# A change to a kernel

A Trainium2 kernel in raw Bass. Each change is traced through the code before it is run; then its result is given, and at the end why.

## The inputs

From the reference program:

~~~python
D_MODEL = 1024
BATCH = 1
SEQ = 256
DEPTH = 1
SSD_INNER = 2 * D_MODEL
SSD_HEAD_DIM = 64
SSD_HEADS = SSD_INNER // SSD_HEAD_DIM
SSD_GROUPS = 8
SSD_HEADS_PER_GROUP = SSD_HEADS // SSD_GROUPS
SSD_STATE = 128
SSD_CONV = 4
SSD_CHUNK = 128
SSD_CONV_DIM = SSD_INNER + 2 * SSD_GROUPS * SSD_STATE
SC_WIDTH = D_MODEL
SC_KERNEL = 3
N_EXPERTS = 64
TOP_K = 8
N_EXPERT_GROUPS = 8
TOPK_EXPERT_GROUPS = 4
D_EXPERT = 256
ROUTED_SCALE = 2.5
MOE_BLOCK = 128
LN_EPS = 1e-5
RMS_EPS = 1e-5
ALPHA = (2.0 * DEPTH) ** 0.25
BETA = (8.0 * DEPTH) ** -0.25
_IN_SIZES = (SSD_INNER, SSD_CONV_DIM, SSD_HEADS, SC_WIDTH, SC_WIDTH, SC_WIDTH, D_MODEL, D_MODEL)
IN_COLS = int(sum(_IN_SIZES))
IN_SPLITS = [int(v) for v in np.cumsum(_IN_SIZES)[:-1]]
DEPTH_2 = 2
HEAD_DIM = 64
FOX_HEADS = 8
FOX_WIDTH = FOX_HEADS * HEAD_DIM
POOL_GROUPS = 4
POOL_WINDOWS = (2, 4, 8, 16)
POOL_WIDTH = D_MODEL - FOX_WIDTH
POOL_GROUP_DIM = POOL_WIDTH // POOL_GROUPS
Q_BLOCK = 128
DECAY_LORA = 64
def setup_inputs(seed=0):
    out = dict(first_inputs(seed))
    for name, value in second_inputs(seed + 1).items():
        if name != "x":
            out[name + "_2"] = value
    return out
def setup_inputs(seed=0):
    import zlib
    import numpy as np
    out = dict(_drawn_inputs(seed))
    spreads = {}
    factors = {'ssd_conv_b': 8.0,
     'ssd_D': 7.569,
     'ssd_norm_w': 2.861,
     'hy_q_gain_2': 4.024,
     'hy_k_gain_2': 4.089,
     'rw_k_k_2': 6.462,
     'rw_ln_b_2': 6.932}
    for name, (base, spread) in spreads.items():
        noise = np.random.default_rng([zlib.crc32(name.encode()), seed]).standard_normal(out[name].shape)
        drawn = base * np.exp(spread * noise) if base else spread * noise
        out[name] = __import__('jax').numpy.asarray(drawn.astype(out[name].dtype))
    for name, factor in factors.items():
        out[name] = (out[name] * factor).astype(out[name].dtype)
    return out
~~~

## The kernel

This version passes the check below. Parts that the changes do not touch are left out, as marked.

~~~python
from contextlib import ExitStack
import concourse.bass as bass
from concourse import mybir
F32 = mybir.dt.float32
F32R = mybir.dt.float32r
I32 = mybir.dt.int32
ALU = mybir.AluOpType
ACT = mybir.ActivationFunctionType
AX_X = mybir.AxisListType.X
P = 128
T = 256
NT = T // P
D = 1024
KC = D // P
INNER = 2 * D
HEADS = 32
GROUPS = 8
HPG = HEADS // GROUPS
# ... lines 19 to 21 left out
EXPERTS = 64
EGROUPS = 8
# ... lines 24 to 30 left out
CH = 64
# ... lines 32 to 36 left out
SLOTS = 6
TW = 2048
BANKS = 8
# ... lines 40 to 51 stand in the diff
               ("yoT", 4), ("rw_o", 4), ("f1T", 4)]
# ... lines 53 to 63 left out
TILES = starts(TILE_STAGES)
UNITS = starts(UNIT_STAGES)
# ... lines 66 to 73 left out
FIRST_STEP = starts([(name, n) for name, n, _ in KINDS])
FIRST_UNIT = starts([(name, n * share) for name, n, share in KINDS])
STEPS, W_UNITS, OVER = FIRST_STEP["end"], FIRST_UNIT["end"], FIRST_UNIT["end"] - EXPERTS
# ... lines 77 to 92 left out
    return [s for s in range(SETS, W_UNITS) if STEP_OF[s - SETS] == i]
def last_step(w):
    return max(STEP_OF[s] for s in range(w, W_UNITS, SETS))
def moe_units():
    order = [("x", 0, 0), ("x", 0, 1)]
    for i in range(STEPS):
        order.append(("gu", i, 0))
        if i:
            order += [("y", i - 1, 0), ("y", i - 1, 1)]
        if i + 1 < STEPS:
# ... lines 103 to 106 left out
MOE = moe_units()
MOE_BANKS = 4
def mu(kind, i, n=0):
    return MOE[kind, i, n]
def rwkv_units():
    order = []
    def units(kind, q, n=1):
        order.extend((kind, q, i) for i in range(n))
# ... lines 115 to 167 left out
ROUTE = starts([("iota", P), ("row", 16), ("part", 1)])
# ... lines 169 to 171 left out
CONST = starts(CONST_COLS)
N_CONST = CONST["end"]
# ... lines 174 to 176 left out
def build(nc, a, out, dbg=None):
    with ExitStack() as ctx:
        ring_at = (nc.sbuf_base + 31) // 32 * 32
        ring = ctx.enter_context(nc.sbuf_tensor("ring", [P, SLOTS, TW], F32))
        ring_lo = nc.alloc_sbuf_tensor_at("ring_lo", [P, SLOTS, TW], F32R, offset=ring_at)
        arena_at = (nc.sbuf_base + 31) // 32 * 32
        arena = ctx.enter_context(nc.sbuf_tensor("arena", [P, 16 * TW], F32))
# ... lines 184 to 197 stand in the diff
            if name not in sems:
                sems[name] = ctx.enter_context(nc.semaphore(name))
            return sems[name]
        def buf(i, n=1):
            return arena[:, i * TW:(i + n) * TW]
# ... lines 203 to 212 left out
        def spread(ap, n):
            return ap.unsqueeze(2).to_broadcast([ap.shape[0], ap.shape[1], n])
        def rows(ap, n):
            return ap.unsqueeze(1).to_broadcast([ap.shape[0], n, ap.shape[1]])
# ... lines 217 to 222 left out
        ident, le, gt, ones = const("ident"), const("le"), const("gt"), const("ones")
# ... lines 224 to 232 left out
        def pb(stage, i):
            return ps[:, bank(stage, i), :]
        def claim(pe, stage, i):
            if use(stage, i):
                pe.wait_ge(sem(f"ps_read{bank(stage, i)}"), use(stage, i))
        def filled(mm, stage, i):
# ... lines 239 to 244 stand in the diff
            eng.wait_ge(sem(f"ps_read{bank(stage, i)}"), use(stage, i) + 1)
# ... lines 246 to 250 left out
        def units_in_bank(n, b):
            return (n - b + BANKS - 1) // BANKS
        def slot(stage, i):
            return (TILES[stage] + i) % SLOTS
        def loaded(pe, stage, i, rounds=0):
            pe.wait_ge(sem(f"w_loaded{slot(stage, i)}"), ((TILES[stage] + i) // SLOTS + 1 + rounds) * 16)
        def used(mm, stage, i):
            mm.then_inc(sem(f"w_used{slot(stage, i)}"), 1)
        def splits(stage, i, rounds=0):
# ... lines 260 to 266 left out
        class Steps:
# ... lines 268 to 274 left out
            def read(self, ins, stage, i):
                ins.then_inc(sem(f"ps_read{bank(stage, i)}"), 1)
                self.eng.wait_ge(sem(f"ps_read{bank(stage, i)}"), use(stage, i) + 1)
        for s in range(SLOTS):
            sem(f"w_loaded{s}")
            sem(f"w_used{s}")
# ... lines 281 to 285 left out
        hT = feat(buf(4))
# ... lines 287 to 292 stand in the diff
        xsF = feat(buf(7, 2))
# ... lines 294 to 296 left out
        b14, b15 = buf(14), buf(15)
# ... lines 298 to 314 left out
        def flat(ap):
            return ap.rearrange("p t e -> p (t e)")
        def pairs_of(ap):
            return ap.rearrange("p (t e) -> p t e", t=NT)
# ... lines 319 to 325 stand in the diff
                              ("total", 2), ("unused", STEPS)])
# ... lines 327 to 329 left out
        key_gate, pair_no, slot_no = routing("key_gate", 16), routing("pair_no", 16), routing("slot_no", 16)
        key_int, pair_int = routing("key_int", 16).bitcast(I32), routing("pair_int", 16).bitcast(I32)
        group_sums, rank, top = routing("group_sums", 16), routing("rank", 16), pairs_of(routing("top", 16))
        total, unused = routing("total", 2), routing("unused", STEPS)
        token_mark = rbuf(6).rearrange("p (q n) -> p q n", n=P)
        row_mark = rbuf(3)[:, 0:16 * STEPS].rearrange("p (q n) -> p q n", q=16)
        gate_mark = rbuf(13)[:, 0:32 * STEPS].rearrange("p (q v n) -> p q v n", q=16, v=2)
        gate_hi = rbuf(13)[:, 32 * STEPS:32 * STEPS + 16]
        same_pair = buf(0)[:, 0:16 * STEPS].rearrange("p (q n) -> p q n", q=16)
        by_expert = buf(0)[0:EXPERTS, D:2 * D]
        cnt, order, part_a, part_b, base, cap, excess, extra, moved, number = (by_expert[:, i:i + 1] for i in range(10))
        larger, equal_before = by_expert[:, 64:128], by_expert[:, 128:192]
        ranked, owned, steps_over = by_expert[:, 192:256], by_expert[:, 256:256 + OVER], by_expert[:, 300:308]
        diagonals = by_expert[:, 320:512].rearrange("p (v e) -> p v e", v=3)
        route = buf(1)[:, D + 256:D + 256 + ROUTE["end"]]
        table = buf(1)[:, D + 512:2 * D]
# ... lines 346 to 364 stand in the diff
        h2_rows = nc.dram_tensor("h2_rows", (T, D), F32).ap()
        hid = buf(5)[:, 0:512].rearrange("p (t n) -> p t n", t=NT)
        sg = buf(5)[:, 512:1024].rearrange("p (t n) -> p t n", t=NT)
        hidT_hi, hidT_lo = (rbuf(5)[:, o:o + 512].rearrange("p (t n) -> p t n", t=NT) for o in (1024, 1536))
        hT_hi, hT_lo = feat(rbuf(4)), feat(rbuf(13))
# ... lines 370 to 448 left out
        def _(pool):
# ... lines 450 to 460 left out
            pool.dma_start(route, a["route"]).then_inc(sem("params1_in"), 16)
            def rest_of_tiles(stage, n, first=0):
                for i in range(first, n):
                    s = slot(stage, i)
                    pool.wait_ge(sem(f"w_hi{s}"), splits(stage, i))
                    pool.tensor_tensor(ring_lo[:, s, :], ring[:, s, :], hi_of(stage, i).bitcast(F32),
                                       ALU.subtract).then_inc(sem(f"w_split{s}"), 1)
# ... lines 468 to 506 left out
            row(buf(7), a["ln1"]).then_inc(sem("ln_in"), 16)
# ... lines 508 to 515 left out
            def gate_up(s):
                pool.indirect_dma_start(gu_w[s % SETS], None, a["moe_gu"], rows_at(s), bounds_check=EXPERTS * P - 1,
                                        oob_is_err=False).then_inc(sem(f"gu_in{s % SETS}"), 16)
            def down(s):
# ... lines 520 to 541 stand in the diff
            gather(2)
            gate_up(4)
# ... lines 544 to 557 left out
            row(buf(0), a["ln2"]).then_inc(sem("ln_in"), 16)
            pool.wait_ge(sem("combined"), STEPS)
            pool.dma_start(b15[:, 768:1024], a["f_w"]).then_inc(sem("hy_params_in"), 16)
            row(b15[:, 64:200], a["rows2"]).then_inc(sem("hy_params_in"), 16)
            pool.dma_start(b15[:, 256:768], a["pool_w"]).then_inc(sem("hy_params_in"), 16)
            pool.dma_start(b14, a["bands"]).then_inc(sem("hy_params_in"), 16)
            all_read(pool, "hy_out", 4)
            pool.dma_start(buf(0, 2)[:, 0:KC * 288], a["lora1"]).then_inc(sem("lora_in"), 16)
# ... lines 566 to 595 left out
        def _(pe):
            late = []
            def carry(mm):
                if late:
                    mm.then_inc(sem(late.pop(0)), 1)
                return mm
            def used_late(stage, i):
                late.append(f"w_used{slot(stage, i)}")
            def split(stage, i, rounds=0):
                pe.wait_ge(sem(f"w_split{slot(stage, i)}"), splits(stage, i, rounds))
            def three(dst, lhs, stage, tile, cols, start, stop):
                hi, lo = lhs
                w, rest = hi_of(stage, tile)[:, cols], ring_lo[:, slot(stage, tile), cols]
                head = pe.matmul(dst, hi, w, start=start, stop=False, skip_group_check=True)
                pe.matmul(dst, hi, rest, start=False, stop=False, skip_group_check=True)
                return head, pe.matmul(dst, lo, w, start=False, stop=stop, skip_group_check=True)
# ... lines 612 to 652 left out
            def small_product(stage, unit, dst, pairs):
                claim(pe, stage, unit)
                for n, (lhs, rhs) in enumerate(pairs):
                    mm = pe.matmul(dst, lhs, rhs, start=(n == 0), stop=(n == len(pairs) - 1))
                    if n == 0 and len(pairs) > 1:
                        carry(mm)
                filled(mm, stage, unit)
# ... lines 660 to 699 left out
            def tokens(t):
# ... lines 701 to 707 stand in the diff
                        if turned and k % 2 == 0:
                            was_read(pe, turned, k // 2)
                        tile = gate_up_tile(j, k // 4)
                        if t == 0 and k % 4 == 0:
                            split(stage, tile, rounds)
                        head, mm = three(ps[:, 5 - t, :], (hT_hi[:, k, tokens(t)], hT_lo[:, k, tokens(t)]),
                                         stage, tile, slice((k % 4) * 512, (k % 4 + 1) * 512), k == 0, k == KC - 1)
                        if k == 0:
# ... lines 716 to 723 stand in the diff
                def turn_hidden(e, t, warm):
                    pe.wait_ge(sem(f"hid{t}"), before + e + 1)
# ... lines 726 to 732 left out
                def down(e, tile, rounds, t, first, last):
# ... lines 734 to 736 left out
                    for f in range(2):
                        for half in range(2):
                            fs = slice(f * P, (f + 1) * P)
                            head, mm = three(ps[:, 2 * t + half, :], (hidT_hi[:, t, fs], hidT_lo[:, t, fs]), stage, tile,
# ... lines 741 to 747 left out
                def step(e, j, rounds=0, first=False, second=False):
                    warm = not first or before > 0
                    gate_up(e, j, rounds, 0, warm, turned=first and TURNED[stage])
                    if not first:
                        turn_hidden(e - 1, 1, warm)
                        down(e - 1, down_tile(j - 1), rounds, 0, second, False)
                    gate_up(e, j, rounds, 1, warm)
                    turn_hidden(e, 0, warm)
# ... lines 756 to 773 stand in the diff
                    step(e, e, first=(e == 0), second=(e == 1))
# ... lines 775 to 778 left out
                    step(e, e)
# ... lines 780 to 785 stand in the diff
                    if t:
                        carry(pe.matmul(dst, ones, picked[:, 0, :], start=True, stop=False, skip_group_check=True))
                    pe.matmul(dst, le, picked[:, t, :], start=(t == 0), stop=True, skip_group_check=True)
                for t in range(NT):
                    mm = pe.matmul(places[:, 2 * EXPERTS:3 * EXPERTS], ones, picked[:, t, :], start=(t == 0),
                                   stop=(t == NT - 1), skip_group_check=True)
                for t in range(NT):
# ... lines 793 to 813 stand in the diff
                    return [(first_of(i) + h, slice(w * h, w * h + w)) for h in range(share_of(i))]
# ... lines 815 to 826 left out
                def gate_up(i):
                    claim(pe, "moe", mu("gu", i))
                    for s, _ in groups(i):
                        pe.wait_ge(sem(f"gu_in{s % SETS}"), 16 * (s // SETS + 1))
                    for k in range(KC):
                        if k % 4 == 0:
                            was_read(pe, "moe", mu("x", i, k // 4))
                        for h, (s, at) in enumerate(groups(i)):
                            mm = pe.matmul(pb("moe", mu("gu", i))[at, :], x_cols[:, k, at],
                                           gu_w[s % SETS][:, k * 512:(k + 1) * 512], start=(k == 0),
                                           stop=(k == KC - 1), skip_group_check=True)
                            if k == h == 0:
                                carry(mm)
                    filled(mm, "moe", mu("gu", i))
# ... lines 841 to 857 left out
                def combine(i):
                    pe.wait_ge(sem("places"), 2 * i + 2)
                    was_read(pe, "moe", mu("y", i, 0))
                    was_read(pe, "moe", mu("y", i, 1))
                    for t in range(NT):
                        for n in range(2):
                            for part in (y_high, y_low):
                                mm = pe.matmul(ps[:, 2 * t + n, :], places_of[:, i % 2, tokens(t)],
# ... lines 866 to 882 stand in the diff
                    gate_up(i)
# ... lines 884 to 890 left out
                down(STEPS - 1)
                combine(STEPS - 2)
                combine(STEPS - 1)
            def partial(stage, u):
                claim(pe, stage, 2 * u)
                dst = pb(stage, 2 * u)
                for k in range(KC):
                    if k % 4 == 0:
                        loaded(pe, stage, 2 * u + k // 4)
                    group = slice(32 * (k % 4), 32 * (k % 4) + 32)
# ... lines 901 to 905 left out
                    if k == 3:
                        used(mm, stage, 2 * u)
                        for half in range(2):
                            r = ADA_ROWS[stage] + 2 * u + half
                            pe.matmul(dst[32 * half:32 * half + 32, 256 * half:256 * half + 256],
                                      ident[0:24, r:r + 1].to_broadcast([24, 32]), ada_bias, start=False, stop=False,
                                      skip_group_check=True)
                filled(mm, stage, 2 * u)
# ... lines 914 to 920 stand in the diff
                    partial(stage, u)
                    spread_sum(stage, u - 1)
# ... lines 923 to 1004 left out
            for u in range(2):
# ... lines 1006 to 1023 stand in the diff
                pe.wait_ge(sem("a0_ready"), t + 1)
                turn_tile("a0T", t)
# ... lines 1026 to 1322 left out
        def _(act):
# ... lines 1324 to 1338 left out
            def round_tile(stage, i, rounds=0, turn=False):
                loaded(act, stage, i, rounds)
                s = slot(stage, i)
                if turn or (stage not in ("ffn0", "ffn1", "moe") and i >= 3):
                    act.wait_ge(sem(f"w_used{slot(stage, i - 3)}"), (TILES[stage] + i - 3) // SLOTS + 1)
                fn(hi_of(stage, i), ring[:, s, :], ACT.Copy).then_inc(sem(f"w_hi{s}"), 1)
# ... lines 1345 to 1348 left out
            def round_tiles(stage, *tiles):
                for i in tiles:
                    round_tile(stage, i)
# ... lines 1352 to 1355 left out
                        fn(rbuf(4)[:, i * 512:(i + 1) * 512], pb(stage, i), ACT.Copy).then_inc(sem("hT_hi"), 1)
# ... lines 1357 to 1359 left out
                               scale=gain[:, 2 * i + c:2 * i + c + 1]).then_inc(sem("hT_hi"), 1)
# ... lines 1361 to 1386 left out
            def warm(func):
                step(fn(sml("warm", 1), sml("one", 1), func))
            def experts(stage):
                before, count = EXPERTS_BEFORE[stage], EXPERTS_OF[stage]
                def gated(e, t):
                    act.wait_ge(sem(f"gu_full{t}"), before + e + 1)
                    fn(sg[:, t, :], ps[:, 5 - t, 0:F_E], ACT.Silu).then_inc(sem(f"sg{t}"), 1)
                def hidden(e, t, warm=True):
                    act.wait_ge(sem(f"hidT_full{t}"), before + e + 1)
                    if warm:
                        act.wait_ge(sem(f"down_done{t}"), before + e)
                    fn(hidT_hi[:, t, :], ps[:, 6 + t, 0:T], ACT.Copy).then_inc(sem(f"hidT_hi{t}"), 1)
                def one(e, j, rounds=0, first=False, second=False, last=False):
# ... lines 1400 to 1410 left out
                    hidden(e, 0, before > 0 or not first)
# ... lines 1412 to 1417 stand in the diff
                one(0, 0, first=True)
# ... lines 1419 to 1425 left out
            def routed():
# ... lines 1427 to 1432 left out
                def y_rounded(i):
                    if i >= 2:
                        act.wait_ge(sem("combined"), i - 1)
                    for n in range(2):
                        full(act, "moe", mu("y", i, n))
                        fn(y_high[:, i % 2, n * 512:(n + 1) * 512], pb("moe", mu("y", i, n)),
                           ACT.Copy).then_inc(sem("y_high"), 1)
                x_half(0)
                for i in range(STEPS):
# ... lines 1442 to 1444 left out
                    fn(sg_s[:, i % 2, :], pb("moe", mu("gu", i))[:, 0:F_E], ACT.Silu).then_inc(sem("sg_s"), 1)
# ... lines 1446 to 1454 left out
                round_tile("hy_in", 0)
                y_rounded(STEPS - 1)
                round_tile("hy_in", 1)
            def partial_sums(stage, *us):
                for u in us:
# ... lines 1460 to 1466 stand in the diff
            partial_sums("ada1", 0, 1, 2, 3)
            round_tile("z", 0)
# ... lines 1469 to 1554 left out
            for i in range(8):
                full(act, "yT", i)
                for c in range(2):
                    fn(y_hi[:, 2 * i + c, :], pb("yT", i)[:, c * T:(c + 1) * T], ACT.Copy,
                       scale=sp_param("norm_w", 16)[:, 2 * i + c:2 * i + c + 1]).then_inc(sem("y_hi"), 1)
            for j in (1, 2):
                round_tile("ssd_out", j, turn=True)
            for j in range(8):
                act.wait_ge(sem("merged"), j + 1)
                fn(hT_hi[:, j, :], ga[:, j, :], ACT.Copy).then_inc(sem("hi_w_o"), 1)
# ... lines 1565 to 1567 left out
                    round_tile("w_o", j - 5, turn=True)
            round_tile("w_o", 3)
# ... lines 1570 to 1576 left out
            scaled_rows(shifted=True)
# ... lines 1578 to 1597 stand in the diff
                root(1, t)
# ... lines 1599 to 1603 left out
            round_tile("hy_in", 2)
# ... lines 1605 to 1607 left out
            for i in range(10):
# ... lines 1609 to 1613 left out
                    round_tile("hy_in", 7)
                    root(32)
                    round_tile("hy_in", 8)
                elif i % 2 == 0 and i:
                    round_ahead("hy_in", i // 2, 10)
                if i == 8:
                    act.wait_ge(sem(f"w_used{slot('hy_in', 7)}"), (TILES["hy_in"] + 7) // SLOTS + 1)
                    round_tile("hy_out", 0)
                    act.wait_ge(sem(f"w_used{slot('hy_in', 8)}"), (TILES["hy_in"] + 8) // SLOTS + 1)
                    round_tile("hy_out", 1)
# ... lines 1624 to 1656 left out
            round_tiles("hy_out", 2, 3)
# ... lines 1658 to 1781 left out
        def _(dve):
# ... lines 1783 to 1854 left out
            def rest_of_tile(stage, i, rounds=0):
                s = slot(stage, i)
                dve.wait_ge(sem(f"w_hi{s}"), splits(stage, i, rounds))
                tt(ring_lo[:, s, :], ring[:, s, :], hi_of(stage, i).bitcast(F32), S).then_inc(sem(f"w_split{s}"), 1)
# ... lines 1859 to 1862 left out
            def rest_of_tiles(stage, *tiles):
                for i in tiles:
                    rest_of_tile(stage, i)
# ... lines 1866 to 1870 left out
                    dve.wait_ge(sem("hT_hi"), hT_hi_seen[0])
# ... lines 1872 to 1889 left out
            def placed(between):
                dve.wait_ge(sem("slots"), 1)
# ... lines 1892 to 1911 left out
                step(dve.tensor_reduce(extra, steps_over, AX_X, A), "marks")
                dve.wait_ge(sem("slots"), 2)
# ... lines 1914 to 1919 left out
                dve.wait_ge(sem("slots"), 3)
# ... lines 1921 to 1927 left out
                dve.wait_ge(sem("slots"), 4)
# ... lines 1929 to 1934 left out
# ... lines 1935 to 1943 stand in the diff
                    dve.wait_ge(sem(f"sg{t}"), before + e + 1)
                    stt(out=hid[:, t, :], in0=ps[:, 5 - t, F_E:2 * F_E], scalar=sml("one", 1), in1=sg[:, t, :],
                        op0=M, op1=M).then_inc(sem(f"hid{t}"), 1)
                def hidden(e, t):
                    dve.wait_ge(sem(f"hidT_hi{t}"), before + e + 1)
                    tt(hidT_lo[:, t, :], ps[:, 6 + t, 0:T], hidT_hi[:, t, :].bitcast(F32), S).then_inc(sem(f"hidT{t}"), 1)
                def one(e, j, rounds=0, first=False, last=False):
# ... lines 1951 to 1957 left out
                    if not first:
                        hidden(e - 1, 1)
                    rest_of_tile(stage, down_tile(j, last), rounds)
# ... lines 1961 to 1970 stand in the diff
# ... lines 1971 to 2091 left out
                    rest_of_tile("w_o", 0)
            rest_of_merged(7)
            rest_of_tiles("w_o", 1, 2, 3)
# ... lines 2095 to 2108 left out
            step(ts(h_tok[:, 1, :], x[:, 1, :], mv[:, 1, 0:1], sml("rs", 1, 1), S, M))
# ... lines 2110 to 2124 stand in the diff
            other = gs2.unsqueeze(2).to_broadcast([P, NT, EGROUPS, EGROUPS])
            own = gs2.unsqueeze(3).to_broadcast([P, NT, EGROUPS, EGROUPS])
# ... lines 2127 to 2133 left out
            for t in range(NT):
                at = slice(t * EXPERTS, (t + 1) * EXPERTS)
                step(dve.max(top[:, t, :], masked[:, at]))
# ... lines 2137 to 2143 stand in the diff
            step(ts(pair_int, key_int, 7, None, ALU.logical_shift_right))
            step(ts(key_int, key_int, P - 1, None, ALU.bitwise_and))
            step(dve.tensor_copy(pair_no, pair_int))
# ... lines 2147 to 2155 stand in the diff
            step(tt(gsel, picked, rt_scores, M))
# ... lines 2157 to 2160 left out
            dve.wait_ge(sem("slots"), 5)
# ... lines 2162 to 2165 left out
            dve.wait_ge(sem("gu_full1"), 1)
# ... lines 2167 to 2174 left out
                read(dve.tensor_copy(x_cols[:, 4:8, :], pb("moe", mu("x", i, 1)).rearrange(
                    "p (k n) -> p k n", n=P)), "moe", mu("x", i, 1))
            def y_rest(i):
# ... lines 2178 to 2184 left out
                for t in range(NT):
                    ts(places_of[:, i % 2, t * P:(t + 1) * P], iota, tok_at[:, t, row_of(i):row_of(i) + 1], None,
                       ALU.is_equal).then_inc(sem("places"), 1)
            dve.wait_ge(sem("slots"), 6)
# ... lines 2189 to 2193 left out
            for i in range(STEPS):
# ... lines 2195 to 2202 left out
                if i + 1 < STEPS:
                    x_half(i + 1)
            y_rest(STEPS - 1)
            rest_of_tile("hy_in", 0)
            for u in range(2):
                was_read(dve, "gate2", 2 * u + 1)
            for t in range(NT):
                part = merged_rows[:, t, :]
                if t == 0:
                    dve.wait_ge(sem("combined"), STEPS)
                step(tt(part[:, 0:D], ps[:, 2 * t:2 * t + 2, :].rearrange("p b n -> p (b n)"), mod_gate[:, 0:D], M))
# ... lines 2214 to 2230 left out
            rest_of_tile("hy_in", 1)
            dve.wait_ge(sem("params1_in"), 80)
            hT_parts("a0T", p2("mix_norm", 8))
            rest_of_tile("hy_in", 2)
# ... lines 2235 to 2251 left out
            rest_of_tile("hy_in", 7)
# ... lines 2253 to 2257 left out
            rest_of_tile("hy_in", 8)
# ... lines 2259 to 2263 left out
            rest_of_tile("hy_in", 9)
            rest_of_tiles("hy_out", 0, 1)
# ... lines 2266 to 2296 left out
            rest_of_tiles("hy_out", 2, 3)
# ... lines 2298 to 2537 left out
    row, col = j % CH, np.arange(CH)[None, :]
# ... lines 2539 to 2552 left out
def _weights(np, v):
# ... lines 2554 to 2565 left out
    def experts(each):
        waiting = None
        for g, u, d in each:
            tok_tiles(np.concatenate([g, u], 1))
            if waiting is not None:
                put(waiting)
            waiting = d.reshape(2, P, D).transpose(1, 0, 2).reshape(P, TW)
        put(waiting)
# ... lines 2574 to 2586 left out
    for j in range(8):
# ... lines 2588 to 2595 stand in the diff
    tok_tiles(np.roll(v["hy_w_out_2"][0], -FOX_W, axis=0))
# ... lines 2597 to 2667 left out
~~~

## The check

Each version is built for the chip and then run in the instruction-level simulator with its race detector on. The run must end, and the outputs must be finite and agree with the reference within bounds. A version can fail by a data race, a semaphore race, a deadlock, NaN or inf, wrong values, a read of memory that it has not written, or a refusal by the build. The simulator fills memory that was never written with NaN and refuses most reads of bytes that still belong to an earlier tile. The race detector takes semaphore waits and drains, with what follows from them, as order. Queue order serves between TensorE's matmuls and transposes, except in the row-tile case below; on another engine it does not order a compute instruction's write after an earlier compute instruction's read, whatever the distance. It also counts as data races, when nothing orders them, two engines on one PSUM bank and 32-partition quadrant, reads included; two matmuls from different row tiles of one tiling mode into one bank and quadrant; and two Pool instructions in which different Q7 cores both read or both write the same 16 partitions, the cores being counted from each operand's start partition. A wait on an engine's compute instruction covers its earlier compute instructions. Most reads of SBUF or PSUM bytes last written under another tensor's name are refused, padding included.

## Change 1, to the kernel above

~~~diff
--- before.py
+++ after.py
@@ -40,12 +40,12 @@
 R_BUFS = (3, 14)
 TILE_STAGES = [("ada1", 8), ("z", 8), ("xbc", 16), ("sc", 12), ("gates", 8), ("sc_out", 4), ("gate1a", 2), ("gate1b", 2),
                ("ssd_out", 8),
-               ("w_o", 4), ("ada2", 8), ("gate2", 4), ("moe", 3), ("hy_in", 10), ("hy_out", 4),
+               ("w_o", 4), ("ada2", 8), ("moe", 3), ("gate2", 4), ("hy_in", 10), ("hy_out", 4),
                ("ffn0", 3 * (D_FF // F_E)), ("rw_r", 4), ("rw_k", 4), ("rw_v", 4), ("rw_o", 4),
                ("ffn1", 3 * (D_FF // F_E))]
 UNIT_STAGES = [("ada1", 8), ("h1T", 4), ("z", 8), ("dt", 3), ("xbc", 32), ("sc", 24), ("dec", 2), ("gates", 16), ("xsT", 8),
                ("BT", 2), ("ssd", 64), ("gate1a", 2), ("sc_out", 8), ("gate1b", 2), ("yT", 8), ("ssd_out", 8), ("w_o", 4),
-               ("ada2", 8), ("gate2", 4), ("h2T", 4), ("router", 3), ("moe", 0), ("a0T", 4), ("f", 3), ("hy_in", 10), ("qkT", 4),
+               ("ada2", 8), ("h2T", 4), ("router", 3), ("gate2", 4), ("moe", 0), ("a0T", 4), ("f", 3), ("hy_in", 10), ("qkT", 4),
                ("att", 24), ("pool", 4), ("mix", 4), ("attT", 2), ("hy_out", 4), ("f0T", 4), ("r0T", 4),
                ("rw_r", 4), ("rw_k", 4), ("rw_v", 4), ("lw", 1), ("la", 1), ("lg", 2), ("w2", 4), ("a2", 4),
                ("g2", 4), ("L", 4), ("PC", 1), ("artT", 8), ("bT", 4), ("kT", 4), ("rk", 117),
@@ -184,14 +184,14 @@
         arena_r = nc.alloc_sbuf_tensor_at("arena_r", [P, (R_BUFS[1] - R_BUFS[0]) * TW], F32R,
                                           offset=arena_at + R_BUFS[0] * TW * 4)
         last_r = nc.alloc_sbuf_tensor_at("last_r", [P, 2, TW], F32R, offset=arena_at + 14 * TW * 4)
-        cst = ctx.enter_context(nc.sbuf_tensor("cst", [P, N_CONST], F32))
-        small = ctx.enter_context(nc.sbuf_tensor("small", [P, 520], F32))
         twin_at = (nc.sbuf_base + 31) // 32 * 32
         twin = ctx.enter_context(nc.sbuf_tensor("twin", [P, TW], F32))
         twin_r = nc.alloc_sbuf_tensor_at("twin_r", [P, TW], F32R, offset=twin_at)
         spare_at = (nc.sbuf_base + 31) // 32 * 32
         spare = ctx.enter_context(nc.sbuf_tensor("spare", [P, 2, TW], F32))
         high = nc.alloc_sbuf_tensor_at("high", [P, 2, TW], F32R, offset=spare_at)
+        cst = ctx.enter_context(nc.sbuf_tensor("cst", [P, N_CONST], F32))
+        small = ctx.enter_context(nc.sbuf_tensor("small", [P, 520], F32))
         ps = ctx.enter_context(nc.psum_tensor("ps", [P, BANKS, 512], F32))
         sems = {}
         def sem(name):
@@ -239,6 +239,8 @@
             mm.then_inc(sem(f"ps_full{bank(stage, i)}"), 1)
         def full(eng, stage, i):
             eng.wait_ge(sem(f"ps_full{bank(stage, i)}"), use(stage, i) + 1)
+        def parts_of(stage, u):
+            return (gate2_parts if stage == "gate2" else ada_parts)[:, u % 2, :]
         def read(ins, stage, i):
             ins.then_inc(sem(f"ps_read{bank(stage, i)}"), 1)
         def was_read(eng, stage, i):
@@ -287,6 +289,7 @@
         mod_gate = buf(1)[:, 0:D]
         c_cols = buf(1)[:, D:D + 256].rearrange("p (k m) -> p k m", m=32)
         ada_parts = buf(14)[:, 512:1536].rearrange("p (s n) -> p s n", s=2)
+        gate2_parts = buf(3)[:, D:2 * D].rearrange("p (s n) -> p s n", s=2)
         stacked = buf(1)[:, D + 512:D + 512 + T]
         ada_bias = buf(1)[0:24, D + 768:2 * D]
         zs = buf(5, 2).rearrange("p (t n) -> p t n", t=NT)
@@ -319,7 +322,9 @@
         rt_scores, biased, picked, gsel, part_no, unit = (pairs_of(b14[:, 128 * i:128 * (i + 1)]) for i in range(6))
         above, equal = b14[:, 768:896], b14[:, 896:1024]
         masked = flat(part_no)
-        best = b14[:, 1024:1152].rearrange("p (q k) -> p q k", k=8)
+        most4, next4 = (b14[:, 1536 + 64 * i:1600 + 64 * i].rearrange("p (q k) -> p q k", k=4) for i in range(2))
+        most2, next2, low2 = (b14[:, 1664 + 32 * i:1696 + 32 * i].rearrange("p (q k) -> p q k", k=2) for i in range(3))
+        most1, next1, low1 = (b14[:, 1760 + 16 * i:1776 + 16 * i].rearrange("p (q k) -> p q k", k=1) for i in range(3))
         match = b14[:, 1024:2048]
         route_small = starts([("rows", 192), ("key", 16), ("key_gate", 16), ("key_int", 16), ("pair_int", 16),
                               ("pair_no", 16), ("slot_no", 16), ("group_sums", 16), ("rank", 16), ("top", 16),
@@ -346,19 +351,19 @@
         gate_tab = table[:, 0:STEPS]
         y_at, x_at = (table[:, STEPS * i:STEPS * (i + 1)].bitcast(I32) for i in (1, 2))
         w_at = table[:, 3 * STEPS:3 * STEPS + W_UNITS].bitcast(I32)
-        ring_sets = {0: 3, 3: 0}
+        ring_sets = {2: 0, 3: 3}
         def ring_set(s):
             return ring[:, ring_sets[s]:ring_sets[s] + 2, :].rearrange("p s n -> p (s n)")
-        gu_w = [ring_set(0), buf(9, 2), buf(7, 2), ring_set(3), buf(5, 2), spare.rearrange("p s n -> p (s n)")]
-        dn_w = [ring[:, 5, :], buf(11), buf(12), ring[:, 2, :], buf(13), twin[:, 0:TW]]
+        gu_w = [buf(9, 2), buf(7, 2), ring_set(2), ring_set(3), buf(5, 2), spare.rearrange("p s n -> p (s n)")]
+        dn_w = [buf(11), buf(12), ring[:, 2, :], ring[:, 5, :], buf(13), twin[:, 0:TW]]
         x_rows = [buf(4)[:, 0:D], buf(4)[:, D:2 * D], buf(0)[:, 0:D]]
         x_cols = buf(0)[:, D:2 * D].rearrange("p (k n) -> p k n", n=P)
         y_high, y_low = (w.rearrange("p (s n) -> p s n", s=2) for w in (rbuf(3), last_r[:, 1, :]))
         places_of = last_r[:, 0, 1536:2048].rearrange("p (s n) -> p s n", s=2)
         tok_at = table[:, 3 * STEPS + W_UNITS:5 * STEPS + W_UNITS].rearrange("p (t n) -> p t n", t=NT)
-        places, row_sums, gate_sums = ps[:, 3, 0:192], ps[:, 7, 0:STEPS], ps[:, 7, STEPS:3 * STEPS]
-        count_col, rank_sums = ps[0:EXPERTS, 3, 192:193], ps[:, 2, 0:EXPERTS]
-        upto_col, expert_sums, owner_sums = ps[0:EXPERTS, 0, 0:1], ps[:, 1, 0:192], ps[:, 1, 192:192 + OVER]
+        places, row_sums, gate_sums = ps[:, 0, 0:192], ps[:, 7, 0:STEPS], ps[:, 7, STEPS:3 * STEPS]
+        count_col, rank_sums = ps[0:EXPERTS, 0, 192:193], ps[:, 1, 0:EXPERTS]
+        upto_col, expert_sums, owner_sums = ps[0:EXPERTS, 0, 193:194], ps[:, 0, 256:448], ps[:, 0, 448:448 + OVER]
         hid_s, sg_s = (b14[:, 512 * i:512 * (i + 1)].rearrange("p (s n) -> p s n", s=2) for i in range(2))
         hid_cols = b14[:, 1024:1536].rearrange("p (s f n) -> p s f n", s=2, f=2)
         merged_rows = tok(buf(3))
@@ -520,22 +525,22 @@
                 pool.indirect_dma_start(dn_w[s % SETS], None, a["moe_dn"], rows_at(s), bounds_check=EXPERTS * P - 1,
                                         oob_is_err=False).then_inc(sem(f"dn_in{s % SETS}"), 16)
             pool.wait_ge(sem("tables"), 1)
-            for s in (3, 4, 5):
-                pool.wait_ge(sem(f"w_used{s}"), (TILES["hy_in"] - 1 - s) // SLOTS + 1)
+            pool.wait_ge(sem("x1_ready"), 1)
             gate_up(0)
             down(0)
-            pool.wait_ge(sem("x1_ready"), 1)
             gate_up(1)
             down(1)
-            gate_up(2)
-            down(2)
-            pool.wait_ge(sem("down_done1"), 1)
-            gate_up(3)
-            down(3)
             pool.wait_ge(sem("h2_stored"), 16)
             pool.wait_ge(sem("tables"), 3)
             gather(0)
             gather(1)
+            pool.wait_ge(sem("down_done1"), 1)
+            for s in range(SLOTS):
+                pool.wait_ge(sem(f"w_used{s}"), (TILES["hy_in"] - 1 - s) // SLOTS + 1)
+            gate_up(2)
+            down(2)
+            gate_up(3)
+            down(3)
             gate_up(5)
             down(5)
             pool.wait_ge(sem("tables"), 4)
@@ -701,7 +706,7 @@
                 return slice(t * P, (t + 1) * P)
             def experts(stage):
                 before, count = EXPERTS_BEFORE[stage], EXPERTS_OF[stage]
-                def gate_up(e, j, rounds, t, warm, beside=None, turned=None):
+                def gate_up(e, j, rounds, t, warm, turned=None):
                     if warm:
                         pe.wait_ge(sem(f"hid{t}"), before + e)
                     for k in range(KC):
@@ -716,8 +721,6 @@
                             carry(head)
                         if t == NT - 1 and k == 3:
                             used(mm, stage, tile)
-                        if beside:
-                            beside(k)
                     mm.then_inc(sem(f"gu_full{t}"), 1)
                     if t == NT - 1:
                         used_late(stage, tile)
@@ -756,18 +759,33 @@
                     if not first:
                         down(e - 1, down_tile(j - 1), rounds, 1, second, False)
                 TURNED = {"ffn0": "f0T", "ffn1": "f1T"}
-                units = UNITS[TURNED.get(stage, "moe")]
-                for b in range(BANKS):
-                    moe = len(MOE) // MOE_BANKS if stage != "moe" and b >= BANKS - MOE_BANKS else 0
-                    pe.wait_ge(sem(f"ps_read{b}"), units_in_bank(units, b) + moe)
+                def banks_read():
+                    units = UNITS[TURNED.get(stage, "moe")]
+                    for b in range(BANKS):
+                        moe = len(MOE) // MOE_BANKS if stage != "moe" and b >= BANKS - MOE_BANKS else 0
+                        pe.wait_ge(sem(f"ps_read{b}"), units_in_bank(units, b) + moe)
+                if stage != "moe":
+                    banks_read()
                 if stage == "moe":
-                    gate_up(0, 0, 0, 0, False)
                     pe.wait_ge(sem("marks"), 1)
                     count_tokens()
-                    gate_up(0, 0, 0, 1, False, beside=rank_experts)
+                    partial("gate2", 0)
+                    for t in range(NT):
+                        pe.wait_ge(sem(f"hid{t}"), 1)
+                    pe.wait_ge(sem("marks"), 2)
+                    rank_experts()
+                    partial("gate2", 1)
+                    pe.wait_ge(sem("marks"), 3)
+                    sum_extra()
+                    spread_sum("gate2", 0)
+                    pe.wait_ge(sem("marks"), 4)
+                    sum_bases()
+                    spread_sum("gate2", 1)
+                    banks_read()
                     turn_hidden(0, 0, False)
                     turn_hidden(0, 1, False)
                     down(0, 2, 0, 0, True, True)
+                    row_table()
                     down(0, 2, 0, 1, True, True)
                     return
                 for e in range(2):
@@ -780,6 +798,21 @@
                 turn_hidden(count - 1, 1, True)
                 down(count - 1, down_tile(count - 1, True), 0, 0, False, True)
                 down(count - 1, down_tile(count - 1, True), 0, 1, False, True)
+            def shared_half(t, half):
+                if t == 0:
+                    split("moe", half)
+                for k in range(4 * half, 4 * half + 4):
+                    head, mm = three(ps[:, 5 - t, :], (hT_hi[:, k, tokens(t)], hT_lo[:, k, tokens(t)]), "moe", half,
+                                     slice((k % 4) * 512, (k % 4 + 1) * 512), k == 0, k == KC - 1)
+                    if k == 4 * half:
+                        carry(head)
+                if half:
+                    mm.then_inc(sem(f"gu_full{t}"), 1)
+                if t == NT - 1:
+                    if half:
+                        used_late("moe", half)
+                    else:
+                        used(mm, "moe", half)
             def count_tokens():
                 for t in range(NT):
                     dst = places[:, t * EXPERTS:(t + 1) * EXPERTS]
@@ -793,21 +826,29 @@
                     mm = pe.matmul(count_col, picked[:, t, :], ones[:, 0:1], start=(t == 0), stop=(t == NT - 1),
                                    skip_group_check=True)
                 mm.then_inc(sem("slots"), 1)
-            def rank_experts(k):
-                if k == 2:
-                    pe.wait_ge(sem("marks"), 2)
-                    pe.matmul(rank_sums, ones[0:EXPERTS, :], ranked, start=True, stop=True,
-                              skip_group_check=True).then_inc(sem("slots"), 1)
-                if k == 4:
-                    pe.wait_ge(sem("marks"), 3)
-                    pe.matmul(upto_col, le[0:EXPERTS, 0:EXPERTS], extra, start=True, stop=True,
-                              skip_group_check=True).then_inc(sem("slots"), 1)
-                if k == 7:
-                    pe.wait_ge(sem("marks"), 4)
-                    pe.matmul(expert_sums, ones[0:EXPERTS, :], diagonals.rearrange("p v e -> p (v e)"), start=True,
-                              stop=True, skip_group_check=True)
-                    pe.matmul(owner_sums, ones[0:EXPERTS, :], owned, start=True, stop=True,
-                              skip_group_check=True).then_inc(sem("slots"), 1)
+            def rank_experts():
+                pe.matmul(rank_sums, ones[0:EXPERTS, :], ranked, start=True, stop=True,
+                          skip_group_check=True).then_inc(sem("slots"), 1)
+            def sum_extra():
+                pe.matmul(upto_col, le[0:EXPERTS, 0:EXPERTS], extra, start=True, stop=True,
+                          skip_group_check=True).then_inc(sem("slots"), 1)
+            def sum_bases():
+                pe.matmul(expert_sums, ones[0:EXPERTS, :], diagonals.rearrange("p v e -> p (v e)"), start=True,
+                          stop=True, skip_group_check=True)
+                pe.matmul(owner_sums, ones[0:EXPERTS, :], owned, start=True, stop=True,
+                          skip_group_check=True).then_inc(sem("slots"), 1)
+            def slot_table(dst, mark, qs):
+                for q in qs:
+                    mm = pe.matmul(dst, token_mark[:, q, :], mark[:, q, :], start=(q == 0), stop=(q == 15),
+                                   skip_group_check=True)
+                    if q == 0:
+                        carry(mm)
+                return mm
+            def row_table():
+                for half in range(2):
+                    pe.wait_ge(sem("marks"), 5 + half)
+                    mm = slot_table(row_sums, row_mark, range(8 * half, 8 * half + 8))
+                mm.then_inc(sem("slots"), 1)
             def routed():
                 def groups(i):
                     w = P // share_of(i)
@@ -866,17 +907,8 @@
                                                part[:, i % 2, n * 512:(n + 1) * 512], start=False,
                                                stop=(i == STEPS - 1), skip_group_check=True)
                     mm.then_inc(sem("combined"), 1)
-                def slot_table(dst, mark):
-                    for q in range(16):
-                        mm = pe.matmul(dst, token_mark[:, q, :], mark[:, q, :], start=(q == 0), stop=(q == 15),
-                                       skip_group_check=True)
-                        if q == 0:
-                            carry(mm)
-                    return mm
-                pe.wait_ge(sem("marks"), 5)
-                slot_table(row_sums, row_mark).then_inc(sem("slots"), 1)
-                pe.wait_ge(sem("marks"), 6)
-                slot_table(gate_sums, gate_mark.rearrange("p q v n -> p q (v n)")).then_inc(sem("slots"), 1)
+                pe.wait_ge(sem("marks"), 7)
+                slot_table(gate_sums, gate_mark.rearrange("p q v n -> p q (v n)"), range(16)).then_inc(sem("slots"), 1)
                 turn_rows(0)
                 pe.wait_ge(sem("tables"), 3)
                 for i in range(STEPS):
@@ -914,7 +946,7 @@
                 used_late(stage, 2 * u + 1)
             def spread_sum(stage, u):
                 was_read(pe, stage, 2 * u)
-                small_product(stage, 2 * u + 1, pb(stage, 2 * u + 1), [(ones, ada_parts[:, u % 2, :])])
+                small_product(stage, 2 * u + 1, pb(stage, 2 * u + 1), [(ones, parts_of(stage, u))])
             def modulation(stage):
                 partial(stage, 0)
                 for u in range(1, 4):
@@ -1006,18 +1038,18 @@
                 product_tok("w_o", (hT_hi, hT_lo), 2 * u, 2 * u)
             modulation("ada2")
             spread_sum("ada2", 3)
-            partial("gate2", 0)
             modulated(pe, "ada2", 0)
             turn_half("h2T", 0)
             modulated(pe, "ada2", 1)
             turn_half("h2T", 1)
-            partial("gate2", 1)
             all_read(pe, "h2T", 4)
             pe.wait_ge(sem("params1_in"), 80)
             stack("router", router_w, EXPERTS, (hT_hi, hT_lo))
-            spread_sum("gate2", 0)
-            spread_sum("gate2", 1)
+            shared_half(0, 0)
             stack_sums("router", const("sum2", EXPERTS), EXPERTS)
+            shared_half(1, 0)
+            shared_half(0, 1)
+            shared_half(1, 1)
             experts("moe")
             routed()
             for t in range(NT):
@@ -1412,6 +1444,10 @@
                 if stage == "moe":
                     gated(0, 0)
                     gated(0, 1)
+                    partial_sums("gate2", 0, 1)
+                    for u in range(2):
+                        full(act, "gate2", 2 * u + 1)
+                        step.read(fn(mod_gate[:, u * 512:(u + 1) * 512], pb("gate2", 2 * u + 1), ACT.Copy), "gate2", 2 * u + 1)
                     hidden(0, 0, False)
                     hidden(0, 1, False)
                     return
@@ -1460,7 +1496,7 @@
                     full(act, stage, 2 * u)
                     if u >= 2:
                         full(act, stage, 2 * u - 3)
-                    step.read(fn(ada_parts[:, u % 2, :], pb(stage, 2 * u), ACT.Copy, scale=1.0 / 32), stage, 2 * u)
+                    step.read(fn(parts_of(stage, u), pb(stage, 2 * u), ACT.Copy, scale=1.0 / 32), stage, 2 * u)
             act.wait_ge(sem("c_in"), 16)
             step(fn(sml("sq", 8), sml("c", 8), ACT.Silu), "c_silu")
             root(2)
@@ -1578,20 +1614,18 @@
             partial_sums("ada2", 2)
             root(1, 1)
             partial_sums("ada2", 3)
+            round_tiles("moe", 0, 1)
             modulated(act, "ada2", 1)
             act.dma_start(h2_rows.rearrange("(t p) n -> p t n", p=P), h_tok).then_inc(sem("h2_stored"), 16)
             hT_parts("h2T")
-            partial_sums("gate2", 0, 1)
-            round_tiles("moe", 0, 1)
+            round_tile("moe", 2)
+            warm(ACT.Sigmoid)
             stacked_sums("router")
-            warm(ACT.Sigmoid)
-            for u in range(2):
-                full(act, "gate2", 2 * u + 1)
-                step.read(fn(mod_gate[:, u * 512:(u + 1) * 512], pb("gate2", 2 * u + 1), ACT.Copy), "gate2", 2 * u + 1)
             for t in range(NT):
                 full(act, "router", 1 + t)
                 step.read(fn(rt_scores[:, t, :], pb("router", 1 + t)[:, 0:EXPERTS], ACT.Sigmoid), "router", 1 + t)
-            round_tile("moe", 2)
+            warm(ACT.Silu)
+            act.wait_ge(sem("h2_stored"), 16)
             experts("moe")
             routed()
             for t in range(NT):
@@ -1935,9 +1969,9 @@
                 step(tt(part_no, part_no, moved_row, M))
                 step(tt(unit, unit, part_no, A))
                 step(tt(unit, unit, picked, M))
+                between()
                 for t in range(NT):
                     step(dve.max(key[:, t, :], unit[:, t, :]))
-                between()
             def experts(stage):
                 before, count = EXPERTS_BEFORE[stage], EXPERTS_OF[stage]
                 def weighed(e, t):
@@ -1961,10 +1995,10 @@
                     weighed(e, 1)
                     hidden(e, 0)
                 if stage == "moe":
-                    weighed(0, 0)
-                    placed(lambda: weighed(0, 1))
                     for t in range(NT):
-                        hidden(0, t)
+                        weighed(0, t)
+                    placed(lambda: hidden(0, 0))
+                    hidden(0, 1)
                     return
                 one(0, 0, first=True)
                 one(1, 1)
@@ -2110,15 +2144,21 @@
             dve.wait_ge(sem("scaled"), scaled_seen[0])
             modulation("ada2")
             hT_parts("h2T")
-            rest_of_tiles("moe", 0, 1)
+            rest_of_tiles("moe", 0, 1, 2)
             def both(ap):
                 return ap.rearrange("p (t e) -> p t e", t=NT)
             was_read(dve, "router", 2)
             was_read(dve, "router", 1)
             step(tt(biased, rt_scores, rows(row1("router_bias", EXPERTS), NT), A))
-            for q in range(2 * EGROUPS):
-                step(dve.max(best[:, q, :], flat(biased)[:, q * 8:(q + 1) * 8]))
-            step(tt(group_sums, best[:, :, 0], best[:, :, 1], A))
+            by_two = flat(biased).rearrange("p (q i e) -> p q i e", q=2 * EGROUPS, e=2)
+            step(tt(most4, by_two[:, :, :, 0], by_two[:, :, :, 1], ALU.max))
+            step(tt(next4, by_two[:, :, :, 0], by_two[:, :, :, 1], ALU.min))
+            for most, next_, new_most, new_next, low in ((most4, next4, most2, next2, low2), (most2, next2, most1, next1, low1)):
+                step(tt(low, most[:, :, 0::2], most[:, :, 1::2], ALU.min))
+                step(tt(new_next, next_[:, :, 0::2], next_[:, :, 1::2], ALU.max))
+                step(tt(new_most, most[:, :, 0::2], most[:, :, 1::2], ALU.max))
+                step(tt(new_next, new_next, low, ALU.max))
+            step(tt(group_sums.unsqueeze(2), most1, next1, A))
             def groups(ap):
                 return ap.rearrange("p (t g o) -> p t g o", t=NT, g=EGROUPS)
             gs2 = both(group_sums)
@@ -2137,7 +2177,6 @@
                 step(dve.match_replace(out=above[:, at], in_to_replace=top[:, t, :], in_values=masked[:, at],
                                        imm_value=2 * NEG))
             step(tt(flat(picked), above, masked, ALU.not_equal), "marks")
-            rest_of_tile("moe", 2)
             experts("moe")
             keys = key.rearrange("p t j -> p (t j)")
             step(ts(key_int, keys, -1.0, None, A))
@@ -2147,9 +2186,11 @@
             step(dve.tensor_copy(slot_no, key_int))
             dve.wait_ge(sem("h2_stored"), 16)
             iota = route[:, ROUTE["iota"]:ROUTE["iota"] + P]
-            step(tt(token_mark, rows(iota, 16), spread(slot_no, P), ALU.is_equal))
             step(tt(same_pair, rows(iota[:, 0:STEPS], 16), spread(pair_no, STEPS), ALU.is_equal))
-            step(tt(row_mark, same_pair, spread(route[:, ROUTE["row"]:ROUTE["row"] + 16], STEPS), M), "marks")
+            step(tt(row_mark, same_pair, spread(route[:, ROUTE["row"]:ROUTE["row"] + 16], STEPS), M))
+            for half in range(2):
+                step(tt(token_mark[:, 8 * half:8 * half + 8, :], rows(iota, 8), spread(slot_no[:, 8 * half:8 * half + 8], P),
+                        ALU.is_equal), "marks")
             same = match.rearrange("p (t j e) -> p t j e", t=NT, e=EXPERTS)
             step(tt(same, key.unsqueeze(3).to_broadcast([P, NT, 8, EXPERTS]),
                     unit.unsqueeze(2).to_broadcast([P, NT, 8, EXPERTS]), ALU.is_equal))
@@ -2588,8 +2629,8 @@
         put(so[:, j * P:(j + 1) * P].reshape(16, P, P).transpose(1, 0, 2).reshape(P, TW))
     tok_tiles(v["w_o"][0])
     tok_tiles(np.concatenate(halves(3 * D), 1))
+    experts([(v["sh_gate"][0], v["sh_up"][0], v["sh_down"][0])])
     tok_tiles(ada[:, 5 * D:6 * D])
-    experts([(v["sh_gate"][0], v["sh_up"][0], v["sh_down"][0])])
     hy = v["hy_w_in_2"][0]
     tok_tiles(hy[:, 0:4 * FOX_W])
     tok_tiles(hy[:, 4 * FOX_W + FOX_H:])
~~~

### Trace

1. The hunks in order.
 - TILE_STAGES puts moe before gate2; UNIT_STAGES puts gate2 after router.
 - cst and small are allocated after twin and spare.
 - `parts_of` and `gate2_parts` (buf(3), columns D:2D) are new.
 - `best` gives way to most/next/low in b14[1536:1808].
 - Expert sets are renumbered: set 2 is ring 0-2, set 3 is ring 3-5.
 - places, count_col, upto_col, expert_sums and owner_sums go to bank 0; rank_sums goes to bank 1.
 - Pool gathers are reordered, with `w_used` waits.
 - PE: `shared_half`, gate2 inside experts, `row_table` between the two downs.
 - ACT: gate2 evacuation moves into experts, and a wait on `h2_stored` is added.
 - DVE: `between()` moves earlier, top-two is a min/max tree, token_mark is in halves, marks are renumbered.
 - Weight order is swapped.

2. Tiles. ada2 starts at 72, so moe is 80-82 (slots 2, 3, 4), gate2 is 83-86 (slots 5, 0, 1, 2), and hy_in stays at 87. `_weights` now emits `experts([...sh_gate...])` before `tok_tiles(ada[:, 5 * D:6 * D])`, so data and numbering agree. Gate2 tile 3 (86) needs slot 2 freed by moe tile 0; `used(mm, "moe", half)` in shared_half(1, 0) does that before partial("gate2", 1).

3. Units. ada2 is 203-210, h2T 211-214 (banks 3-6), router 215-217 (banks 7, 0, 1), gate2 218-221 (banks 2, 3, 4, 5), end 222. Does shared_half overwrite something in banks 5 and 4? `all_read(pe, "h2T", 4)` precedes it, and router and stack_sums use banks 7, 0 and 1. Each half-group stays alone in its bank, so no start flag clears it midway.

4. Gate2 against the shared gate/up sums: partial 0 goes to bank 2, free. partial 1 (bank 4) and spread 1 (bank 5) come after `pe.wait_ge(sem(f"hid{t}"), 1)` for both t. hid follows sg on DVE, so ACT and DVE have both finished with banks 4 and 5.

5. Bank 0 now holds five results. count_tokens waits marks 1, which DVE raises after was_read of router 1 and 2, so the old contents of banks 0 and 1 are read. Each new start=True clears bits, not data, and the groups are finished when cleared. Columns 0:192, 192, 193, 256:448 and 448:448+OVER are disjoint; owned sits in 256:256+OVER below column 300, so OVER is at most 44 and 492 fits 512.

6. Can DVE read bank 0 while PE writes it? sum_extra is released by marks 3, raised with `extra`; DVE then waits slots 2, handles lines left out, then waits slots 3. rank_sums, the result slots 2 announces, is in bank 1, apart from the write to upto_col. If the left-out lines read `places` there, this would collide; nothing printed says they do. sum_bases waits marks 4, and DVE next waits slots 4.

7. After slots 4 DVE reads bank 0 for unit, part_no and the sums. down(0, ..., t=0) then writes `ps[:, 2 * t + half, :]`, banks 0 and 1. The moved `between()` is hidden(0, 0), which raises hidT0 after `step(tt(unit, unit, picked, M))`; a wait on it covers the earlier DVE reads. The wait itself lies in down's left-out lines, but down needs hidT_lo as an operand. The keys' max touches SBUF only. This order closes the bank question.

8. Deadlock test. PE: count, partial 0, hid, marks 2, rank, partial 1, marks 3, spread 0, marks 4, spread 1, banks_read, turns. ACT: gated twice, then gate2 partial reads 0 and 1, then reads of units 1 and 3, then hidden. Its wait for unit 2 comes after PE's partial 1, which needs no ACT result that follows. DVE weighs both halves before placed; hidden(0, 0) waits for the turn, which follows sum_bases. banks_read counts 222 units, all read by then. No cycle.

9. row_table. Marks 5 and 6 are the two token_mark halves, raised after DVE's hidden(0, 1); row_sums in bank 7 therefore follows both reads of the turned hidden there. Shapes are [P, 8, 128] on each side. slot_table start is q==0 and stop q==15 across the halves. Gate marks become 7, matching `pe.wait_ge(sem("marks"), 7)`. The DVE step that raises it lies in left-out lines; the `gu_full1` wait suggests it follows the row_sums read, as gate_mark overlays hT_lo.

10. Pool. Wait values for slots 0-5 are 15, 15, 15, 14, 14, 14, the tile counts below 87. Does each arrive? moe 1 is carried by count_tokens' `carry`; gate2's odd tiles by later carries; the down tile at the latest by slot_table's gate_sums at q==0, which needs DVE marks 7 and nothing from the waiting Pool. gather(0) no longer waits down_done1 but writes buf(4), hT_hi: tables 3 follows slots 5, raised by row_table, which follows every shared_half matmul on PE. Sets 0 and 1 take buf 7-12 after x1_ready, as those buffers did before.

11. gate2_parts in buf(3). row_mark takes 16*STEPS columns; gate_mark's 32*STEPS+16 within 2048 bounds STEPS at 63, so row_mark ends by 1008 and misses D:2D. An earlier h_tok there, if so placed, is closed by `act.wait_ge(sem("h2_stored"), 16)` and by hT_parts having seen the h2T transposes. ACT writes it under arena before PE's spread_sum, which waits was_read.

12. table overlays ada_bias, which partial("gate2") still reads at k == 3. Both partials precede sum_bases on PE, so a table write after slots 4 is safe; owner data does not exist earlier. mod_gate (columns 0:D) and route (from D+256) do not meet it.

13. Top-two tree: [P,16,4] to [P,16,2] to [P,16,1]; next = max(max of nexts, min of mosts) is right. Each operation is stepped. b14[1536:1808] misses ada_parts (512:1536); other earlier holders there are left out. The allocation move changes no sizes except alignment.

14. The hy_in loader reads ring_sets in left-out lines; slots and sets stay aligned, three slots a set. The riskiest new access is down's write to bank 0 after DVE's reads of it, closed by `between()` sitting after unit. No printed line fails, so the forecast is a pass, with the left-out reads of step 6 and the loader as the remaining doubt.

Verdict before the run: it passes the check (chance of passing: 73 in 100).

### Result

The version passed the check. It also gave the right result on a Trainium2 chip.

## Why change 1 passed

A near version failed with a data race:

~~~text
PsumBankConflict: PSUM bank conflict (core 0): Activation READ(ps) and the earlier PE WRITE(ps) both use PSUM bank 4, partitions 0-31, and nothing orders them: the earlier instruction is PE instruction #3028 and engine Activation is only synchronized with PE instructions through #3020.
Prior Instruction I-5047 :  PE Matmult wait:S[w_loaded5]>=224 out=[dt.float32@ps_set+2048:[[4096, 32], [1, 512]]] in=[dt.float32@ring_set+10240:[[12288, 128], [1, 512]], dt.float32@arena_set+3072:[[32768, 128], [1, 32]]] start_tensor_calc=True stop_tensor_calc=False tile_size=(128, 32) tile_position=(0, 0) 
[cut]
~~~

From that version to this one (the hunks that bear on the fault; 6 others are left out):

~~~diff
--- before.py
+++ after.py
@@ -46,5 +46,5 @@
 UNIT_STAGES = [("ada1", 8), ("h1T", 4), ("z", 8), ("dt", 3), ("xbc", 32), ("sc", 24), ("dec", 2), ("gates", 16), ("xsT", 8),
                ("BT", 2), ("ssd", 64), ("gate1a", 2), ("sc_out", 8), ("gate1b", 2), ("yT", 8), ("ssd_out", 8), ("w_o", 4),
-               ("ada2", 8), ("h2T", 4), ("router", 3), ("moe", 0), ("a0T", 4), ("f", 3), ("hy_in", 10), ("qkT", 4),
+               ("ada2", 8), ("h2T", 4), ("router", 3), ("gate2", 4), ("moe", 0), ("a0T", 4), ("f", 3), ("hy_in", 10), ("qkT", 4),
                ("att", 24), ("pool", 4), ("mix", 4), ("attT", 2), ("hy_out", 4), ("f0T", 4), ("r0T", 4),
                ("rw_r", 4), ("rw_k", 4), ("rw_v", 4), ("lw", 1), ("la", 1), ("lg", 2), ("w2", 4), ("a2", 4),
@@ -95,5 +95,5 @@
     return max(STEP_OF[s] for s in range(w, W_UNITS, SETS))
 def moe_units():
-    order = [("part", 0, 0), ("part", 1, 0), ("gate", 0, 0), ("gate", 1, 0), ("x", 0, 0), ("x", 0, 1)]
+    order = [("x", 0, 0), ("x", 0, 1)]
     for i in range(STEPS):
         order.append(("gu", i, 0))
@@ -240,8 +240,4 @@
         def full(eng, stage, i):
             eng.wait_ge(sem(f"ps_full{bank(stage, i)}"), use(stage, i) + 1)
-        def part_unit(stage, u):
-            return ("moe", mu("part", u)) if stage == "gate2" else (stage, 2 * u)
-        def gate_unit(stage, u):
-            return ("moe", mu("gate", u)) if stage == "gate2" else (stage, 2 * u + 1)
         def parts_of(stage, u):
             return (gate2_parts if stage == "gate2" else ada_parts)[:, u % 2, :]
@@ -764,12 +760,17 @@
                         down(e - 1, down_tile(j - 1), rounds, 1, second, False)
                 TURNED = {"ffn0": "f0T", "ffn1": "f1T"}
-                units = UNITS[TURNED.get(stage, "moe")]
-                for b in range(BANKS):
-                    moe = len(MOE) // MOE_BANKS if stage != "moe" and b >= BANKS - MOE_BANKS else 0
-                    pe.wait_ge(sem(f"ps_read{b}"), units_in_bank(units, b) + moe)
+                def banks_read():
+                    units = UNITS[TURNED.get(stage, "moe")]
+                    for b in range(BANKS):
+                        moe = len(MOE) // MOE_BANKS if stage != "moe" and b >= BANKS - MOE_BANKS else 0
+                        pe.wait_ge(sem(f"ps_read{b}"), units_in_bank(units, b) + moe)
+                if stage != "moe":
+                    banks_read()
                 if stage == "moe":
                     pe.wait_ge(sem("marks"), 1)
                     count_tokens()
                     partial("gate2", 0)
+                    for t in range(NT):
+                        pe.wait_ge(sem(f"hid{t}"), 1)
                     pe.wait_ge(sem("marks"), 2)
                     rank_experts()
@@ -925,6 +925,6 @@
                 combine(STEPS - 1)
             def partial(stage, u):
-                claim(pe, *part_unit(stage, u))
-                dst = pb(*part_unit(stage, u))
+                claim(pe, stage, 2 * u)
+                dst = pb(stage, 2 * u)
                 for k in range(KC):
                     if k % 4 == 0:
~~~

The easiest place to break is PSUM bank 4, which holds token half 1's shared gate/up sums, written to `ps[:, 5 - t, :]` by `shared_half`. ACT reads those sums in `gated(0, 1)`. That read raises `sg1`, not `ps_read4`, so `claim` in `partial` cannot see it.

In this version gate2 is units 218 to 221. `partial("gate2", 0)` therefore writes bank 2, and `partial("gate2", 1)` writes bank 4. Before the second, PE runs `pe.wait_ge(sem(f"hid{t}"), 1)` for both t. DVE raises `hid` after waiting on `sg`, so both engines have finished with banks 4 and 5.

In the near version part 0 was the first moe unit, in bank 4 by `BANKS - MOE_BANKS`, and no `hid` wait stood before it. The message shows this: `ps_set+2048` is bank 4 (2048 / 512), `ring_set+10240` is slot 5, and `w_loaded5` >= 224 is round 14, tile 83, the first gate2 tile. ACT knew PE only through #3020, while the write was #3028. The unprinted ACT read is likely `gated(0, 1)`.

The deciding rule is in the check and the message: two engines on one bank and quadrant need an order. The Trainium skill's PSUM page says such a pair, when both access the bank at the same time, raises a hardware error on trn2.

The trace in hindsight. Step 4 decided it: bank 2 for part 0, and `hid` for both t before banks 4 and 5. It gave that pair a few lines, and step 14 ranked bank 0 as the riskiest access, while the near run broke on bank 4. Steps 6, 7, 9, 10 and 11 rest partly on left-out lines: DVE's reads of bank 0, the wait in `down`, the placing of marks 7, tables 3 after slots 5, and what buf(3) held before. The pass settles, for the simulator, step 6's doubt about `places` and step 14's about the hy_in loader. The chip run gave the right result.

To carry over. When a product is moved in beside sums that sit outside the bank-unit counting, check that its bank is free by a wait that covers those readers, such as one on the semaphore they actually raise or, as here, on `hid`, raised behind a wait on `sg`; the bank's own `ps_read` count does not cover them.
